# A change to a kernel

A Trainium2 kernel in raw Bass. Each change is traced through the code before it is run; then its result is given, and at the end why.

## The inputs

From the reference program:

~~~python
D_MODEL = 1024
BATCH = 1
SEQ = 512
DEPTH = 1
PLE_DIM = 256
D_FF = 2816
GM_HEADS = 4
GM_HEAD_DIM = 128
GM_WIDTH = GM_HEADS * GM_HEAD_DIM
GM_CHUNK = 128
DN_HEADS = 4
DN_HEAD_DIM = 128
DN_WIDTH = DN_HEADS * DN_HEAD_DIM
DN_CHUNK = 64
N_DIR = 2
CONV_WIDTH = 5
MIX_WIDTH = GM_WIDTH + DN_WIDTH
EPS = 1e-6
SPLITS = (GM_WIDTH, 2 * GM_WIDTH, 2 * GM_WIDTH + 3 * DN_WIDTH, 2 * GM_WIDTH + 4 * DN_WIDTH,
          2 * GM_WIDTH + 4 * DN_WIDTH + N_DIR * DN_HEADS)
IN_COLS = 2 * GM_WIDTH + 4 * DN_WIDTH + 2 * N_DIR * DN_HEADS
kernel_name = 'hybrid_gmlp_gdn_macaron_encoder'
_drawn_inputs = setup_inputs
def setup_inputs(seed: int = 0) -> dict:
    key = jax.random.key(seed)
    ks = jax.random.split(key, 32)
    f32 = jnp.float32
    L = DEPTH
    def nrm(i, shape, scale):
        return jax.random.normal(ks[i], shape, f32) * scale
    def gain(i, shape):
        return 1.0 + nrm(i, shape, 0.05)
    x = nrm(0, (BATCH, SEQ, D_MODEL), 1.0)
    p = nrm(1, (DEPTH, BATCH, SEQ, PLE_DIM), 1.0)
    a_log = jnp.log(jax.random.uniform(ks[13], (L, N_DIR, DN_HEADS), f32, 1.0, 16.0))
    dt = jnp.exp(jax.random.uniform(ks[14], (L, N_DIR, DN_HEADS), f32, math.log(1e-3), math.log(1e-1)))
    dt_bias = dt + jnp.log(-jnp.expm1(-dt))
    return {
        'x': x,
        'p': p,
        'ffn1_norm': gain(2, (L, D_MODEL)),
        'ffn1_w_gate': nrm(3, (L, D_MODEL, D_FF), D_MODEL ** -0.5),
        'ffn1_w_up': nrm(4, (L, D_MODEL, D_FF), D_MODEL ** -0.5),
        'ffn1_w_down': nrm(5, (L, D_FF, D_MODEL), D_FF ** -0.5),
        'mix_norm': gain(6, (L, D_MODEL)),
        'w_in': nrm(7, (L, D_MODEL, IN_COLS), D_MODEL ** -0.5),
        'gm_ln_g': gain(8, (L, GM_HEADS, GM_HEAD_DIM)),
        'gm_ln_b': nrm(9, (L, GM_HEADS, GM_HEAD_DIM), 0.02),
        'gm_ws': nrm(10, (L, GM_HEADS, GM_CHUNK, GM_CHUNK), GM_CHUNK ** -0.5),
        'gm_bs': 1.0 + nrm(11, (L, GM_HEADS, GM_CHUNK), 0.1),
        'dn_conv_w': nrm(12, (L, CONV_WIDTH, 3 * DN_WIDTH), CONV_WIDTH ** -0.5),
        'dn_a_log': a_log,
        'dn_dt_bias': dt_bias,
        'dn_out_norm': gain(15, (L, DN_HEAD_DIM)),
        'w_out': nrm(16, (L, MIX_WIDTH, D_MODEL), MIX_WIDTH ** -0.5),
        'ffn2_norm': gain(17, (L, D_MODEL)),
        'ffn2_w_gate': nrm(18, (L, D_MODEL, D_FF), D_MODEL ** -0.5),
        'ffn2_w_up': nrm(19, (L, D_MODEL, D_FF), D_MODEL ** -0.5),
        'ffn2_w_down': nrm(20, (L, D_FF, D_MODEL), D_FF ** -0.5),
        'ple_proj': nrm(21, (L, PLE_DIM, D_MODEL), PLE_DIM ** -0.5),
        'ple_norm': gain(22, (L, D_MODEL)),
        'ple_gate_norm': gain(23, (L, D_MODEL)),
        'ple_gate_w': nrm(24, (L, D_MODEL, D_MODEL), D_MODEL ** -0.5),
        'ple_gate_b': nrm(25, (L, D_MODEL), 0.02),
        'final_norm': gain(26, (D_MODEL,)),
    }
def setup_inputs(seed=0):
    import zlib
    import numpy as np
    out = dict(_drawn_inputs(seed))
    spreads = {}
    factors = {'gm_ln_g': 3.47,
     'gm_ln_b': 8.0,
     'dn_out_norm': 3.674,
     'ffn2_norm': 3.811,
     'ple_norm': 10.168,
     'ple_gate_norm': 25.493,
     'ple_gate_b': 60.864}
    for name, (base, spread) in spreads.items():
        noise = np.random.default_rng([zlib.crc32(name.encode()), seed]).standard_normal(out[name].shape)
        drawn = base * np.exp(spread * noise) if base else spread * noise
        out[name] = __import__('jax').numpy.asarray(drawn.astype(out[name].dtype))
    for name, factor in factors.items():
        out[name] = (out[name] * factor).astype(out[name].dtype)
    return out
~~~

## The kernel

This version passes the check below. Parts that the changes do not touch are left out, as marked.

~~~python
import concourse.bass as bass
from concourse import mybir
from contextlib import ExitStack
P = 128
D = 1024
KT = D // P
T = 512
TT = T // P
FF = 2816
FP = FF // (2 * P)
HD = 4
NJ = 16
# ... lines 13 to 17 left out
WIN = F1 + 3 * FP
WOUT = WIN + 12
# ... lines 20 to 23 left out
B = 32
NB = P // B
NI = 2 * TT * HD * NB
assert NI == P
def build(nc, io):
# ... lines 29 to 31 left out
    with ctx:
        cursor = [(nc.sbuf_base + 63) // 64 * 64]
        def sb(name, shape, dt=f32, offset=None):
            n = 1 if dt == i8 else 4
            for s in shape[1:]:
                n *= s
            if offset is None:
                offset = cursor[0]
                cursor[0] += (n + 63) // 64 * 64
            return nc.alloc_sbuf_tensor_at(name, shape, dt, offset=offset)
        def sem(name):
            return ctx.enter_context(nc.semaphore(name))
        hT = sb("hT", [P, KT, T])
        x_at = cursor[0]
        xhi = sb("xhi", [P, KT, T], f32r)
        xlo = sb("xlo", [P, KT, T], f32r)
# ... lines 48 to 50 left out
        ident = sb("ident", [P, P])
        ones = sb("ones", [P, P])
        eps = sb("eps", [P, 1])
# ... lines 54 to 58 left out
        ss = sb("ss", [P, 8])
        std = sb("std", [P, 8])
        rstd = sb("rstd", [P, 8])
# ... lines 62 to 64 left out
        rrow = sqsum
# ... lines 66 to 91 left out
        nx_at = cursor[0]
        NTm = sb("NTm", [P, 2, HD, P])
        vn = sb("vn", [P, 2, HD, P])
        svb = sb("svb", [P, 2, T], offset=nx_at + 4096)
# ... lines 96 to 102 stand in the diff
        lrs = sb("lrs", [P, 16], offset=d_at + 5504)
# ... lines 104 to 111 stand in the diff
        kkd = sb("kkd", [P, TT, HD, B], offset=uT_at)
        gsT = sb("gsT", [32, 2, P], offset=uT_at + 2048)
        Xi = sb("Xi", [P, B, B], offset=oT_at)
        Zi = sb("Zi", [P, B, B], offset=oT_at + 4096)
        prod = sb("prod", [P, 256], offset=zg_at)
# ... lines 117 to 122 left out
        Rm = sb("Rm", [P, 2, 2, HD, P], offset=x_at + 16384)
# ... lines 124 to 126 left out
        vg = sb("vg", [P, TT, T], offset=tmp_at)
# ... lines 128 to 135 left out
        eT = sb("eT", [P, KT, T])
        fbc = sb("fbc", [P, D])
        otile = sb("otile", [P, TT, D])
        fjunk = sb("fjunk", [P, TT, T])
# ... lines 140 to 142 left out
        ps = ctx.enter_context(nc.psum_tensor("ps", [P, 8, T], f32))
# ... lines 144 to 146 left out
        vec_in, bc_in, ab_in, ws_in, p_in, f_in = [sem(s) for s in ("vec_in", "bc_in", "ab_in", "ws_in", "p_in", "f_in")]
        g1_in, g1_tr, g1_done = sem("g1_in"), sem("g1_tr"), sem("g1_done")
        const_step, const_done = sem("const_step"), sem("const_done")
        xtr_done, vtr_done, hx_act, hx_dve, cols_done, ss0_done = [
            sem(s) for s in ("xtr_done", "vtr_done", "hx_act", "hx_dve", "cols_done", "ss0_done")]
        gr_done, silu_done, ur_done, gu_done, guhi_done, gulo_done = [
            sem(s) for s in ("gr_done", "silu_done", "ur_done", "gu_done", "guhi_done", "gulo_done")]
        rr_done, y_used = sem("rr_done"), sem("y_used")
        z_scaled, ab_scaled, pair_scaled = sem("z_scaled"), sem("ab_scaled"), sem("pair_scaled")
        out_done, h_done, sq_done, acc_done = [sem(s) for s in ("out_done", "h_done", "sq_done", "acc_done")]
        stats_done, std_done, rstd_done, rb_done = [sem(s) for s in ("stats_done", "std_done", "rstd_done", "rb_done")]
        xhi_done, x_ready = sem("xhi_done"), sem("x_ready")
# ... lines 159 to 172 stand in the diff
            sem(s) for s in ("grow_done", "kk_done", "kq_done", "dpre_done", "dm_done", "em_done", "pm_done", "nt_done")]
        qd_done, o_tr, o_init = sem("qd_done"), sem("o_transposed"), sem("o_init")
        t_mm, t_copy, w_mm, x_upd, wt_mm, y_upd = [sem(s) for s in ("t_mm", "t_copy", "w_mm", "x_upd", "wt_mm", "y_upd")]
        s_zero, ks_mm, r_done, v_mm, vn_done, vs_done, o_mm, s_mm, s_upd, o_acc = [
# ... lines 177 to 186 stand in the diff
        own = lambda d, b: slice(64 * d + 16 * b, 64 * d + 16 * b + 16)
        ch = lambda jj: jj if jj >= 8 else (jj + 4) % 8
        BANK = [(o + 4) % 8 for o in range(KT)]
        def square_sum(eng, E, og, o):
# ... lines 191 to 193 left out
            E.tensor_tensor(out=sqsum[:], in0=tmp[:, 0, :] if o == 1 else sqsum[:], in1=tmp[:, o % 4, :], op=ALU.add).then_inc(acc_done, 1)
# ... lines 195 to 199 left out
        def _(sp):
# ... lines 201 to 227 left out
            for t in range(TT):
                sp.dma_start(xtok[:, t, :], xv[:, t, :]).then_inc(x_in[t], 16)
# ... lines 230 to 233 left out
            for s, c0 in enumerate((0, 256)):
                load(WIN + 6 + s, (WIN + 6 + s) % 2, wi[:, c0:c0 + 256].rearrange("(k p) n -> p k n", p=P))
            for s in range(2):
                load(WIN + 8 + s, (WIN + 8 + s) % 2, wi[512 * s:512 * (s + 1), 512:1024].rearrange("(k p) n -> p k n", p=P), 512)
            for s, c0 in enumerate((2560, 2816)):
# ... lines 239 to 244 stand in the diff
                load(GATE + s, (GATE + s) % 2, col_pair(io["ple_gate_w"][0], s))
            ov = io["out"][0].rearrange("(t p) n -> p t n", p=P)
            for t in range(TT):
                sp.wait_ge(f_out, t + 1)
                sp.wait_ge(f_half, t + 1)
                sp.dma_start(ov[:, t, :], otile[:, t, :]).then_inc(stored, 16)
            sp.wait_ge(stored, 16 * TT)
        @block.gpsimd
        def _(pool):
# ... lines 254 to 277 left out
            for l in range(2):
                s = B << l
                v = lev[:, l, :, :].rearrange("p d (b e r) -> p d b e r", e=2, r=s)
                for d in range(2):
# ... lines 282 to 284 left out
                    lo = s if d == 0 else 0
                    sel(part, [[-2 * s, P // (2 * s)], [0, s]], -lo, 1, ALU.is_ge, 0.0)
                    sel(part, [[2 * s, P // (2 * s)], [0, s]], lo + s - 1, -1, ALU.is_ge, 0.0)
            pool.wait_ge(const_step, step[0])
            pool.sem_inc(const_done, 1)
            for o in range(1, KT):
                square_sum(pool, nc.gpsimd, 0, o)
# ... lines 292 to 303 stand in the diff
            pool.wait_ge(kkd_done, 16)
            pool.dma_start(io["kk_rows"], kkd[:].rearrange("p c h i -> p (c h) i")).then_inc(kk_stored, 16)
            pool.wait_ge(kk_stored, 16)
# ... lines 307 to 340 stand in the diff
                    pool.wait_ge(em_done, it + 1)
                    if pr >= 2:
                        pool.wait_ge(o_mm, it - 3)
# ... lines 344 to 348 left out
            pool.dma_start(fbc[:], io["final_norm"].rearrange("(a n) -> a n", a=1).broadcast_to([P, D])).then_inc(f_in, 16)
        @block.tensor
        def _(pe):
            mm = nc.tensor.matmul
            def three(out, whi_, wlo_, hi_, lo_, start, stop):
                mm(out, whi_, hi_, start=start, stop=False)
                mm(out, whi_, lo_, start=False, stop=False)
                return mm(out, wlo_, hi_, start=False, stop=stop)
# ... lines 357 to 460 left out
            for s in range(6):
# ... lines 462 to 473 left out
                if s == 0:
                    pe.wait_ge(ws_in, 16)
                    for h in range(HD):
# ... lines 477 to 492 stand in the diff
                        if c >= 2:
                            pe.wait_ge(kkd_done, 4 * (c - 1))
                        for h in range(HD):
                            last = mm(ps[:, 5 + c % 2, h * P:(h + 1) * P], kT[:, h, c * P:(c + 1) * P], kT[:, h, c * P:(c + 1) * P], start=True, stop=True)
                        last.then_inc(kkd_mm, 1)
                if s == 4:
# ... lines 499 to 501 left out
                    mm(ps[:, 7, 96:128], ones[:], gg, start=True, stop=True).then_inc(cum_done, 1)
# ... lines 503 to 529 left out
            for s in range(2):
                n = WIN + 10 + s
                pe.wait_ge(lo_done, n + 1)
                pe.wait_ge(ugelu, s + 1)
# ... lines 534 to 540 stand in the diff
            def heads(bank, lhs, rhs_, done, start=True, stop=True):
                for h in range(HD):
                    last = mm(ps[:, bank, h * P:(h + 1) * P], lhs(h), rhs_(h), start=start, stop=stop)
# ... lines 544 to 561 left out
            def kq(pr, x):
                c, tok = toks(pr, x)
                pe.wait_ge(nt_done, 2 * pr + x + 1)
                heads(2 + x, lambda h: kT[:, h, tok], lambda h: qT[:, h, tok], kq_done)
            def transpose_blocks(pr, x):
                pe.wait_ge(r_init, 2 * pr + x + 1)
                pe.wait_ge(em_done, 2 * pr + x + 1)
                for h in range(HD):
                    last = nc.tensor.transpose(ps[:, x, h * P:(h + 1) * P], Rm[:, pr % 2, x, h], ident[:])
                last.then_inc(o_tr, 1)
            def t_step(pr, li, x):
                if li == 0:
                    pe.wait_ge(o_init, 2 * pr + x + 1)
                else:
                    pe.wait_ge(x_upd, 2 * pr + x + 1)
                heads(x, lambda h: NTm[:, x, h], lambda h: X(pr, x)[:, h], t_mm)
            def w_step(pr, x):
                pe.wait_ge(t_copy, 4 * pr + x + 1)
                pe.wait_ge(pm_done, 2 * pr + x + 1)
                heads(2 + x, lambda h: Y(pr, x)[:, h], lambda h: Tm[:, x, h], w_mm)
# ... lines 582 to 588 left out
            def ks_step(pr, x):
                c, tok = toks(pr, x)
                pe.wait_ge(s_upd, 2 * pr - 1 + x) if pr else pe.wait_ge(s_zero, 1)
                heads(6 + x, lambda h: kT[:, h, tok], lambda h: St[:, x, h], ks_mm)
            def v_step(pr, x):
                pe.wait_ge(y_upd, 4 * pr + 3 + x)
                pe.wait_ge(r_done, 2 * pr + x + 1)
                heads(6 + x, lambda h: Y(pr, x)[:, h], lambda h: rhs[:, x, h], v_mm)
            def s_step(pr, x):
                c, tok = toks(pr, x)
                pe.wait_ge(vs_done, 2 * pr + x + 1)
                heads(6 + x, lambda h: ktok[:, c, h], lambda h: vs[:, x, h], s_mm)
            def o_step(pr, x):
                it = 2 * pr + x
# ... lines 603 to 610 left out
            both = (0, 1)
            for pr in range(TT + 1):
                sc, iv = pr - 1, pr < TT
# ... lines 614 to 616 left out
                if iv:
                    for x in both:
                        grow(pr, x)
                    if pr == 0:
# ... lines 621 to 652 stand in the diff
                        wt_step(pr, 0, x)
                    for x in both:
# ... lines 655 to 660 stand in the diff
                for k in range(k0, k1):
                    pe.wait_ge(y_ready, k + 1)
                    for f in range(2):
                        last = three(ps[:, BANK[2 * s + f], :], wcol(whi, n)[:, k, f * P:(f + 1) * P], wcol(wlo, n)[:, k, f * P:(f + 1) * P],
                                     xhi[:, k, :], xlo[:, k, :], k == 0, k == KT - 1)
# ... lines 666 to 741 left out
        def _(act):
# ... lines 743 to 802 left out
            for k in range(2, KT, 2):
                A(hT[:, k, :], ps[:, k, :], ACT.Copy).then_inc(hx_act, 1)
# ... lines 805 to 810 left out
            A(cols[:, 8:109], ps[:, 4, 0:101], ACT.Copy).then_inc(cols_done, 1)
            act.wait_ge(p_tr, 1)
            A(pTf[:], ps[:, 6:8, :], ACT.Copy).then_inc(p_copy, 1)
            ffn(0, F1)
            hi(WIN, WIN % 2)
# ... lines 816 to 821 stand in the diff
            def ktok_evac(jj):
                act.wait_ge(tok_tr, jj + 1)
                A(ktok[:, :, jj, :], ps[:, 5 + jj % 2, :].rearrange("p (c d) -> p c d", c=TT), ACT.Copy).then_inc(ktok_done, 1)
            def kkd_evac(c):
                act.wait_ge(kkd_mm, c + 1)
                for b in range(NB):
                    A(kkd[b * B:(b + 1) * B, c], ps[b * B:(b + 1) * B, 5 + c % 2, :].rearrange("p (h n) -> p h n", h=HD)[:, :, b * B:(b + 1) * B],
                      ACT.Copy).then_inc(kkd_done, 1)
            for s in range(6):
# ... lines 831 to 853 left out
                if s == 3:
                    abv = ps[:, 7, 0:64].rearrange("p (c j) -> p c j", j=16)
# ... lines 856 to 882 left out
            act.wait_ge(zi_dve, 3)
            A(Ei[:], Ei[:], ACT.Exp).then_inc(zi_exp, 1)
            act.wait_ge(kk_stored, 16)
            act.wait_ge(gin_in, 8 * 16)
            act.wait_ge(pair_scaled, 1)
            A(uT[:, 0:2, :], ps[:, 0:2, :], ACT.Gelu_apprx_tanh).then_inc(ugelu, 1)
            hi(WIN + 9, (WIN + 9) % 2)
            act.wait_ge(pair_scaled, 2)
            A(uT[:, 2:4, :], ps[:, 2:4, :], ACT.Gelu_apprx_tanh).then_inc(ugelu, 1)
            hi(WIN + 10, (WIN + 10) % 2)
            act.wait_ge(w_done, WIN + 10)
            act.wait_ge(tok_tr, 8)
# ... lines 895 to 908 stand in the diff
                for x in range(2):
                    it = 2 * pr + x
                    act.wait_ge(dpre_done, it + 1)
                    if pr:
                        act.wait_ge(qd_done, it - 1)
                    A(Em[:, x], ps4(x), ACT.Exp).then_inc(em_done, 1)
                    A(Dm[:, x], Dm[:, x], ACT.Exp).then_inc(dm_done, 1)
            def others(pr):
                for x in range(2):
                    act.wait_ge(o_tr, 2 * pr + x + 1)
                    A(Om[:, pr % 2, x], ps4(x), ACT.Copy).then_inc(o_init, 1)
# ... lines 920 to 926 left out
            def v_evac(pr):
                for x in range(2):
                    c, it = (pr, TT - 1 - pr)[x], 2 * pr + x
# ... lines 930 to 960 left out
            for h in range(HD):
                act.wait_ge(y_step, HD + h + 1)
                A(xhi[:, 4 + h, :], oT[:, h, :], ACT.Copy).then_inc(yhi_done, 1)
# ... lines 964 to 969 left out
            act.wait_ge(p_copy, 1)
            act.wait_ge(w_done, PROJ - 2)
            A(pThi[:], pTf[:], ACT.Copy).then_inc(pt_hi, 1)
            hi(PROJ, PROJ % 2)
            squares(2, G_GATE)
# ... lines 975 to 981 stand in the diff
                    act.wait_ge(e_acc, max(1, o - 4))
                A(tmp[:, o % 4, :], ps[:, BANK[o], :], ACT.Square).then_inc(e_sq, 1)
# ... lines 984 to 986 left out
            A(std[:, 4:8], ps[:, 2, 0:4], ACT.Sqrt, bias=eps[:], scale=1.0 / D).then_inc(e_std, 1)
            rows_copy(3, bank=1)
            hi(GATE + 2, GATE % 2)
            def scale_first(t):
                act.wait_ge(f_rstd, t + 1)
                A(otile[:, t, 0:T], otile[:, t, 0:T], ACT.Copy, scale=rstd[:, t:t + 1]).then_inc(f_out, 1)
            for o in range(KT):
                if o == 2:
                    hi(GATE + 3, (GATE + 1) % 2)
                if o == KT - 1:
# ... lines 997 to 1012 stand in the diff
            scale_first(TT - 1)
        @block.vector
        def _(dve):
            V = nc.vector
            stt = nc.vector.scalar_tensor_tensor
            def lo(n, p):
                dve.wait_ge(hi_done, n + 1)
                V.tensor_tensor(out=wlo[p][:], in0=raw[p][:], in1=whi[p][:].bitcast(f32), op=ALU.subtract).then_inc(lo_done, 1)
# ... lines 1021 to 1077 left out
            for k in range(4, KT):
                x_lo(0, k, G_FFN1)
            lo(F1 + 1, (F1 + 1) % 2)
# ... lines 1081 to 1088 stand in the diff
                dve.wait_ge(w_done, WIN + jj // 2 + 1)
                V.tensor_tensor(out=ps[:, jj % 4, :], in0=ps[:, jj % 4, :], in1=rrow[:], op=ALU.mult).then_inc(z_scaled, 1)
            def pair_scale(b, n, done):
                dve.wait_ge(w_done, n + 1)
                V.tensor_tensor(out=ps[:, b:b + 2, :], in0=ps[:, b:b + 2, :], in1=rrow[:].unsqueeze(1).broadcast_to([P, 2, T]),
                                op=ALU.mult).then_inc(done, 1)
# ... lines 1095 to 1106 left out
            def nkv_evac(jj):
                dve.wait_ge(tok_tr, jj - 3)
                V.tensor_tensor(out=nkv[:, :, jj - 8, :], in0=ps[:, 5 + jj % 2, :].rearrange("p (c d) -> p c d", c=TT),
                                in1=nk[:, (jj - 8) * 4:(jj - 7) * 4].unsqueeze(2).broadcast_to([P, TT, P]), op=ALU.mult).then_inc(nkv_done, 1)
            for s in range(6):
                z_scale(2 * s)
                z_scale(2 * s + 1)
# ... lines 1114 to 1119 stand in the diff
                    stt(out=aa, in0=aa, scalar=0.0, in1=ea, op0=ALU.max, op1=ALU.add).then_inc(gate_dve, 1)
                    V.tensor_scalar(s2, be, 1.0, None, ALU.add).then_inc(gate_dve, 1)
                    dve.wait_ge(gate_dve, 3)
                    V.reciprocal(be, s2).then_inc(gate_dve, 1)
                    for d in range(2):
                        last = stt(out=gg[:, 16 * d:16 * d + 16].rearrange("p (c h) -> p c h", c=TT),
                                   in0=aa.rearrange("p (c j) -> p c j", c=TT)[:, :, 4 * d:4 * d + 4], scalar=-1.0,
                                   in1=bc8[:, 16 + 4 * d:20 + 4 * d].unsqueeze(1).broadcast_to([P, TT, HD]), op0=ALU.mult, op1=ALU.mult)
                    last.then_inc(gate_dve, 1)
                    dve.wait_ge(nk_done, 1)
                    V.reciprocal(rk2, nk).then_inc(rk_step, 1)
                    dve.wait_ge(rk_step, 1)
# ... lines 1132 to 1140 stand in the diff
                if s == 4:
                    dve.wait_ge(cum_done, 1)
                    dve.wait_ge(col_act, 1)
                    V.tensor_copy(Gc, ps[:, 7, 64:96]).then_inc(col_dve, 1)
                    dve.wait_ge(col_dve, 1)
                    V.tensor_tensor(out=egd, in0=ps[:, 7, 96:128], in1=Gc, op=ALU.subtract).then_inc(col_dve, 1)
# ... lines 1147 to 1166 left out
            dve.wait_ge(gin_in, 8 * 16)
            V.tensor_scalar(gi, gi, sgn[:], None, ALU.mult).then_inc(zi_dve, 1)
            dve.wait_ge(zi_dve, 1)
            row = lambda a: a.unsqueeze(2).broadcast_to([P, B, B])
            col = lambda a: a.unsqueeze(1).broadcast_to([P, B, B])
            V.tensor_tensor(out=Ei[:], in0=row(gi), in1=col(gi), op=ALU.subtract).then_inc(zi_dve, 1)
            dve.wait_ge(zi_dve, 2)
            V.tensor_scalar(Ei[:], Ei[:], 0.0, None, ALU.min).then_inc(zi_dve, 1)
# ... lines 1175 to 1188 stand in the diff
                    if m:
                        dve.wait_ge(xi_step, 2 * m)
                    w = prod[:, 0:nr * ncol].rearrange("p (r c) -> p r c", r=nr)
                    V.tensor_tensor(out=w, in0=Zi[:, m + 1:B, m:m + 1].broadcast_to([P, nr, ncol]),
                                    in1=Xi[:, m:m + 1, 0:ncol].broadcast_to([P, nr, ncol]), op=ALU.mult).then_inc(xi_step, 1)
                    dve.wait_ge(xi_step, 2 * m + 1)
                    V.tensor_tensor(out=Xi[:, m + 1:B, 0:ncol], in0=Xi[:, m + 1:B, 0:ncol], in1=w, op=ALU.add).then_inc(
                        xi_step if m < B - 2 else xi_done, 1)
            lo(WIN + 9, (WIN + 9) % 2)
            pair_scale(2, WIN + 7, pair_scaled)
            substitute(0, 10)
            lo(WIN + 10, (WIN + 10) % 2)
# ... lines 1201 to 1214 stand in the diff
            for t in range(TT):
                for h in range(HD):
# ... lines 1217 to 1242 stand in the diff
                if pr:
                    dve.wait_ge(pm_done, it - 1)
                for h in range(HD):
                    last = stt(out=Dm[:, x, h], in0=ps[:, x, h * P:(h + 1) * P], scalar=Gc[:, q + h:q + h + 1], in1=negm[:, x, :],
                               op0=ALU.subtract, op1=ALU.add)
                last.then_inc(dpre_done, 1)
            def nt(pr, x):
                c, it, q = cell(pr, x)
                dve.wait_ge(dm_done, it + 1)
                dve.wait_ge(kk_done, it + 1)
# ... lines 1253 to 1258 left out
            def p_mul(pr, x):
                c, it, q = cell(pr, x)
# ... lines 1261 to 1272 left out
            def r_step(pr, x):
                c, it, q = cell(pr, x)
# ... lines 1275 to 1281 left out
            def vs_step(pr, x):
                c, it, q = cell(pr, x)
# ... lines 1284 to 1288 left out
            def o_out(pr, x):
                c, it, q = cell(pr, x)
# ... lines 1291 to 1297 left out
            def s_update(pr, x):
                c, it, q = cell(pr, x)
# ... lines 1300 to 1304 left out
            def y_lo(h):
                dve.wait_ge(yhi_done, h + 1)
                V.tensor_tensor(out=xlo[:, h, :], in0=uT[:, h, :], in1=xhi[:, h, :].bitcast(f32), op=ALU.subtract).then_inc(y_ready, 1)
            for pr in range(TT + 1):
                sc, iv = pr - 1, pr < TT
# ... lines 1310 to 1312 left out
                if sc >= 0:
                    for x in both:
                        r_step(sc, x)
# ... lines 1316 to 1323 stand in the diff
                if iv:
# ... lines 1325 to 1332 stand in the diff
                    y_lo(0)
                    y_lo(1)
                if sc >= 0:
                    for x in both:
                        o_out(sc, x)
# ... lines 1338 to 1353 stand in the diff
                dve.wait_ge(osq, h + 1)
                V.tensor_tensor(out=oT[:, h, :], in0=oT[:, h, :], in1=zg[:, h, :], op=ALU.mult).then_inc(y_step, 1)
            dve.wait_ge(ost, 1)
            V.tensor_scalar(misc[:, 16:32], misc[:, 16:32], EPS, None, ALU.mult).then_inc(rk_step, 1)
            dve.wait_ge(rk_step, 4)
            stt(out=misc[:, 0:16], in0=ps[:, 0, 0:16], scalar=1.0 / P, in1=misc[:, 16:32], op0=ALU.mult, op1=ALU.add).then_inc(osd, 1)
# ... lines 1360 to 1389 left out
            V.reciprocal(rstd[:, 4:8], std[:, 4:8]).then_inc(e_rstd, 1)
            dve.wait_ge(rr_done, 4)
            def gate_scale(o):
                dve.wait_ge(g_six, 1) if o == 6 else dve.wait_ge(w_done, GATE + o // 2 + 1)
                if o >= 2:
                    dve.wait_ge(ge_done, o - 1)
                V.tensor_tensor(out=sgm[:, o % 2, :], in0=ps[:, BANK[o], :], in1=rrow[:], op=ALU.mult).then_inc(gs_scaled, 1)
            gate_scale(0)
# ... lines 1398 to 1404 stand in the diff
                dve.wait_ge(sg_done, o + 1)
                dve.wait_ge(en_done, 8)
                V.tensor_tensor(out=eT[:, o, :], in0=eT[:, o, :], in1=sgm[:, o % 2, :], op=ALU.mult).then_inc(ge_done, 1)
                dve.wait_ge(ge_done, o + 1)
                V.tensor_tensor(out=hT[:, o, :], in0=hT[:, o, :], in1=eT[:, o, :], op=ALU.add).then_inc(hf_done, 1)
# ... lines 1410 to 1414 left out
                if o == 5:
                    gate_scale(6)
                    dve.wait_ge(f_in, 16)
                    dve.wait_ge(f_first, 1)
# ... lines 1419 to 1425 stand in the diff
                dve.wait_ge(f_std, t + 1)
                V.reciprocal(rstd[:, t:t + 1], std[:, t:t + 1]).then_inc(f_rstd, 1)
                dve.wait_ge(f_rstd, t + 1)
                stt(out=otile[:, t, T:D], in0=ps[:, t, :], scalar=rstd[:, t:t + 1], in1=fbc[:, T:D], op0=ALU.mult, op1=ALU.mult).then_inc(f_half, 1)
# ... lines 1430 to 1432 left out
def kernel(**inputs):
# ... lines 1434 to 1437 left out
    arrays, io = {}, {}
    for name in _INS:
        a = np.ascontiguousarray(inputs[name])
        arrays[f"in_{name}"] = a
        io[name] = nc.dram_tensor(f"in_{name}", a.shape, mybir.dt.from_np(a.dtype), kind="ExternalInput").ap()
    io["out"] = nc.dram_tensor("out_0", (1, T, D), mybir.dt.float32, kind="ExternalOutput").ap()
    io["kk_rows"] = nc.dram_tensor("kk_rows", (P, TT * HD, B), mybir.dt.float32, kind="Internal").ap()
    io["inv_rows"] = nc.dram_tensor("inv_rows", (P, B, B), mybir.dt.float32, kind="Internal").ap()
# ... lines 1446 to 1448 left out
~~~

## The check

Each version is built for the chip and then run in the instruction-level simulator with its race detector on. The run must end, and the outputs must be finite and agree with the reference within bounds. A version can fail by a data race, a semaphore race, a deadlock, NaN or inf, wrong values, a read of memory that it has not written, or a refusal by the build. The simulator fills memory that was never written with NaN and refuses most reads of bytes that still belong to an earlier tile. The race detector takes semaphore waits and drains, with what follows from them, as order. Queue order serves between TensorE's matmuls and transposes, except in the row-tile case below; on another engine it does not order a compute instruction's write after an earlier compute instruction's read, whatever the distance. It also counts as data races, when nothing orders them, two engines on one PSUM bank and 32-partition quadrant, reads included; two matmuls from different row tiles of one tiling mode into one bank and quadrant; and two Pool instructions in which different Q7 cores both read or both write the same 16 partitions, the cores being counted from each operand's start partition. A wait on an engine's compute instruction covers its earlier compute instructions. Most reads of SBUF or PSUM bytes last written under another tensor's name are refused, padding included.

## Change 1, to the kernel above

~~~diff
--- before.py
+++ after.py
@@ -96,7 +96,10 @@
         d_at = cursor[0]
         Dm = sb("Dm", [P, 2, HD, P])
         Em = sb("Em", [P, 2, HD, P])
-        wab = sb("wab", [P, KT * 16], offset=d_at)
+        wab = sb("wab", [P, 240], offset=d_at)
+        wabhi = sb("wabhi", [P, 240], f32r, offset=d_at + 960)
+        wablo = sb("wablo", [P, 240], f32r, offset=d_at + 1920)
+        abT = sb("abT", [16, T], offset=d_at + 2880)
         bns = sb("bns", [P, 16, 6], offset=d_at + 4928)
         mv = sb("mv", [P, 16, 2], offset=d_at + 5312)
         lsd = sb("lsd", [P, 16], offset=d_at + 5440)
@@ -104,8 +107,8 @@
         t_at = cursor[0]
         Tm = sb("Tm", [P, 2, HD, P])
         wsraw = sb("wsraw", [P, HD, P], offset=t_at)
-        lng = sb("lng", [P, T], offset=t_at)
-        lnb = sb("lnb", [P, T], offset=t_at + 2048)
+        lng = sb("lng", [P, T], offset=nx_at + 4096)
+        lnb = sb("lnb", [P, T], offset=nx_at + 6144)
         wsT = sb("wsT", [P, HD, P])
         xb = sb("xb", [P, 2, TT, HD, B])
         bsb = sb("bsb", [P, T])
@@ -159,14 +162,14 @@
         conv_tap, conv_done, zact_done, zsq_done, qk_stat, tok_tr, ktok_done, nkv_done = [
             sem(s) for s in ("conv_tap", "conv_done", "zact_done", "zsq_done", "qk_stat", "tok_tr", "ktok_done", "nkv_done")]
         nk_done, rk_step = sem("nk_done"), sem("rk_step")
-        ab_mm = sem("ab_mm")
+        wab_hi, wab_step, ab_mm, ab_tr = [sem(s) for s in ("wab_hi", "wab_step", "ab_mm", "ab_tr")]
         gate_act, gate_dve, cum_done, col_act, col_dve = [sem(s) for s in ("gate_act", "gate_dve", "cum_done", "col_act", "col_dve")]
         vgelu, ln_step, ln_sd, ln_done, ws_tr, ws_done, ugelu, sv_done, gm_step, gm_done = [
             sem(s) for s in ("vgelu", "ln_step", "ln_sd", "ln_done", "ws_tr", "ws_done", "ugelu", "sv_done", "gm_step", "gm_done")]
         zg_done = sem("zg_done")
         tap0 = sem("tap0")
-        kkd_mm, kkd_done, gs_tr, gs_done, kin_in, gin_in, zi_dve, zi_exp, xi_init, xi_step, xi_done = [
-            sem(s) for s in ("kkd_mm", "kkd_done", "gs_tr", "gs_done", "kin_in", "gin_in", "zi_dve", "zi_exp", "xi_init", "xi_step", "xi_done")]
+        kkd_mm, kkd_done, gs_tr, gs_done, kin_in, gin_in, zi_dve, zi_exp, xi_step, xi_done = [
+            sem(s) for s in ("kkd_mm", "kkd_done", "gs_tr", "gs_done", "kin_in", "gin_in", "zi_dve", "zi_exp", "xi_step", "xi_done")]
         kk_stored, inv_stored = sem("kk_stored"), sem("inv_stored")
         xb_in, r_zero, r_init = sem("xb_in"), sem("r_zero"), sem("r_init")
         grow_done, kk_done, kq_done, dpre_done, dm_done, em_done, pm_done, nt_done = [
@@ -177,10 +180,10 @@
             sem(s) for s in ("s_zero", "ks_mm", "r_done", "v_mm", "vn_done", "vs_done", "o_mm", "s_mm", "s_upd", "o_acc")]
         osq, ost, osd, oscale, orow, y_step, yhi_done, y_ready = [
             sem(s) for s in ("osq", "ost", "osd", "oscale", "orow", "y_step", "yhi_done", "y_ready")]
-        p_tr, p_copy, pt_hi, pt_lo, e_mm, e_copy, e_sq, e_acc = [
-            sem(s) for s in ("p_tr", "p_copy", "pt_hi", "pt_lo", "e_mm", "e_copy", "e_sq", "e_acc")]
+        p_tr, p_copy, pt_hi, pt_lo, e_mm, e_sq, e_acc = [
+            sem(s) for s in ("p_tr", "p_copy", "pt_hi", "pt_lo", "e_mm", "e_sq", "e_acc")]
         e_stats, e_std, e_rstd, e_rb, en_done, gs_scaled = [sem(s) for s in ("e_stats", "e_std", "e_rstd", "e_rb", "en_done", "gs_scaled")]
-        f_first, g_six, f_mul, f_sq0, f_bias, f_half = [sem(s) for s in ("f_first", "g_six", "f_mul", "f_sq0", "f_bias", "f_half")]
+        f_first, g_six, f_mul, f_bias, f_half = [sem(s) for s in ("f_first", "g_six", "f_mul", "f_bias", "f_half")]
         sg_done, ge_done, hf_done, f_tr, f_ss, f_std, f_rstd, f_out, stored = [
             sem(s) for s in ("sg_done", "ge_done", "hf_done", "f_tr", "f_ss", "f_std", "f_rstd", "f_out", "stored")]
         block = ctx.enter_context(nc.Block())
@@ -239,6 +242,14 @@
                 load(WIN + 10 + s, (WIN + 10 + s) % 2, wi[:, c0:c0 + 256].rearrange("(k p) n -> p k n", p=P))
             for s in range(4):
                 load(WOUT + s, (WOUT + s) % 2, col_pair(io["w_out"][0], s))
+                if s == 1:
+                    sp.wait_ge(xi_done, 1)
+                    sp.dma_start(io["inv_rows"], Xi[:]).then_inc(inv_stored, 16)
+                    sp.wait_ge(inv_stored, 16)
+                    for d in range(2):
+                        for b in range(NB):
+                            sp.dma_start(xb[b * B:(b + 1) * B, d].rearrange("j c h i -> j (c h) i"),
+                                         io["inv_rows"][own(d, b)].rearrange("q j i -> j q i")).then_inc(xb_in, 16)
             ffn(F2, io["ffn2_w_gate"][0], io["ffn2_w_up"][0], io["ffn2_w_down"][0])
             load(PROJ, PROJ % 2, row_pair(io["ple_proj"][0], 0), D)
             for s in range(4):
@@ -292,12 +303,11 @@
             pool.wait_ge(w_done, WIN)
             pool.wait_ge(gulo_done, FP)
             pool.dma_start(wsraw[:], io["gm_ws"][0].rearrange("h i j -> i h j")).then_inc(ws_in, 16)
-            pool.dma_start(wab[:].rearrange("p (k n) -> p k n", n=16),
+            pool.dma_start(wab[:, 0:128].rearrange("p (k n) -> p k n", n=16),
                            io["w_in"][0][:, 3072:3088].rearrange("(k p) n -> p k n", p=P)).then_inc(ab_in, 16)
             pool.dma_start(bc8[:, 0:8], io["dn_dt_bias"].rearrange("a h d -> a (h d)").broadcast_to([P, 8])).then_inc(bc_in, 16)
             pool.dma_start(bc8[:, 8:16], io["dn_a_log"].rearrange("a h d -> a (h d)").broadcast_to([P, 8])).then_inc(bc_in, 16)
             pool.dma_start(bsb[:], io["gm_bs"].rearrange("a h d -> a (h d)").broadcast_to([P, T])).then_inc(bc_in, 16)
-            pool.wait_ge(ws_tr, 1)
             pool.dma_start(lng[:], io["gm_ln_g"].rearrange("a h d -> a (h d)").broadcast_to([P, T])).then_inc(bc_in, 16)
             pool.dma_start(lnb[:], io["gm_ln_b"].rearrange("a h d -> a (h d)").broadcast_to([P, T])).then_inc(bc_in, 16)
             nc.gpsimd.memset(St[:], 0.0).then_inc(s_zero, 1)
@@ -307,34 +317,21 @@
             for d in range(2):
                 for b in range(NB):
                     pool.dma_start(Zi[own(d, b)], io["kk_rows"][b * B:(b + 1) * B].rearrange("j q i -> q j i")).then_inc(kin_in, 16)
-            pool.wait_ge(xi_done, 1)
-            pool.dma_start(io["inv_rows"], Xi[:]).then_inc(inv_stored, 16)
-            pool.wait_ge(inv_stored, 16)
-            for d in range(2):
-                for b in range(NB):
-                    pool.dma_start(xb[b * B:(b + 1) * B, d].rearrange("j c h i -> j (c h) i"),
-                                   io["inv_rows"][own(d, b)].rearrange("q j i -> j q i")).then_inc(xb_in, 16)
             pool.wait_ge(w_done, WOUT)
             pool.wait_ge(zsq_done, 8)
-            def blocks(pr):
+            def zero_blocks(pr):
                 for x in range(2):
-                    c, it = (pr, TT - 1 - pr)[x], 2 * pr + x
-                    if it:
-                        pool.wait_ge(r_init, it)
                     if pr >= 2:
-                        pool.wait_ge(v_mm, it - 3)
+                        pool.wait_ge(v_mm, 2 * pr + x - 3)
                     nc.gpsimd.memset(Rm[:, pr % 2, x], 0.0).then_inc(r_zero, 1)
-                    if pr == 0 and x == 0:
-                        pool.wait_ge(xb_in, 16 * 8)
-                    pool.wait_ge(r_zero, it + 1)
-                    for b in range(NB):
-                        last = nc.gpsimd.tensor_copy(Rm[b * B:(b + 1) * B, pr % 2, x, :, b * B:(b + 1) * B], xb[b * B:(b + 1) * B, x, c])
-                    last.then_inc(r_init, 1)
-            blocks(0)
+            zero_blocks(0)
+            pool.wait_ge(ln_step, 34)
+            nc.gpsimd.tensor_tensor(out=vg[:], in0=vg[:], in1=lng[:].unsqueeze(1).broadcast_to([P, TT, T]), op=ALU.mult).then_inc(ln_step, 1)
+            pool.wait_ge(ln_step, 35)
+            nc.gpsimd.tensor_tensor(out=vg[:], in0=vg[:], in1=lnb[:].unsqueeze(1).broadcast_to([P, TT, T]), op=ALU.add).then_inc(ln_done, 1)
             for pr in range(TT):
                 if pr < TT - 1:
-                    blocks(pr + 1)
-                pool.wait_ge(r_init, min(2 * pr + 4, 8))
+                    zero_blocks(pr + 1)
                 for x in range(2):
                     c = pr if x == 0 else TT - 1 - pr
                     it = 2 * pr + x
@@ -477,16 +474,18 @@
                         last = nc.tensor.transpose(ps[:, 7, h * P:(h + 1) * P], wsraw[:, h], ident[:])
                     last.then_inc(ws_tr, 1)
                 if s == 1:
-                    pe.wait_ge(ab_in, 16)
+                    pe.wait_ge(wab_step, 2)
                     pe.wait_ge(ws_done, 1)
-                    for c in range(TT):
-                        for k in range(KT):
-                            w = wab[:, k * 16:(k + 1) * 16]
-                            mm(ps[:, 7, c * 16:(c + 1) * 16], xhi[:, k, c * P:(c + 1) * P].bitcast(f32), w, start=(k == 0), stop=False)
-                            last = mm(ps[:, 7, c * 16:(c + 1) * 16], xlo[:, k, c * P:(c + 1) * P].bitcast(f32), w, start=False, stop=(k == KT - 1))
+                    for k in range(KT):
+                        last = three(ps[:, 7, :], wabhi[:, k * 16:k * 16 + P], wablo[:, k * 16:k * 16 + P], xhi[:, k, :], xlo[:, k, :], k == 0, k == KT - 1)
                     last.then_inc(ab_mm, 1)
                 if s >= 1:
                     qkv_post(s - 1)
+                if s == 2:
+                    pe.wait_ge(ab_scaled, 1)
+                    for c in range(TT):
+                        last = nc.tensor.transpose(ps[:, 7, c * 16:(c + 1) * 16], abT[:, c * P:(c + 1) * P], ident[0:16, 0:16])
+                    last.then_inc(ab_tr, 1)
                 if s in (3, 4):
                     pe.wait_ge(ktok_done, 4)
                     for c in (2 * s - 6, 2 * s - 5):
@@ -534,7 +533,7 @@
                 col_slot(n, 2 * s, 2 * s + 1)
             def spatial():
                 pe.wait_ge(ln_done, 1)
-                for h in range(HD):
+                for h in (2, 3, 0, 1):
                     for c in range(TT):
                         last = mm(ps[:, 4 + h, c * P:(c + 1) * P], vg[:, c, h * P:(h + 1) * P], wsT[:, h], start=True, stop=True)
                     last.then_inc(sv_done, 1)
@@ -621,32 +620,32 @@
                         pe.wait_ge(zg_done, 2)
                     for x in both:
                         kk(pr, x)
-                if pr == 0:
-                    spatial()
+                if pr == 1:
+                    pe.wait_ge(gm_done, 2)
+                if sc >= 0:
+                    for x in both:
+                        ks_step(sc, x)
+                if iv:
+                    for x in both:
+                        transpose_blocks(pr, x)
+                if sc >= 0:
+                    for x in both:
+                        v_step(sc, x)
+                if iv:
+                    for x in both:
+                        kq(pr, x)
+                    for x in both:
+                        t_step(pr, 0, x)
+                if 0 <= sc < TT - 1:
+                    for x in both:
+                        s_step(sc, x)
+                if iv:
+                    for x in both:
+                        w_step(pr, x)
                 if pr == 1:
                     pe.wait_ge(gm_done, 4)
                 if sc >= 0:
                     for x in both:
-                        ks_step(sc, x)
-                if iv:
-                    for x in both:
-                        transpose_blocks(pr, x)
-                if sc >= 0:
-                    for x in both:
-                        v_step(sc, x)
-                if iv:
-                    for x in both:
-                        kq(pr, x)
-                    for x in both:
-                        t_step(pr, 0, x)
-                if 0 <= sc < TT - 1:
-                    for x in both:
-                        s_step(sc, x)
-                if iv:
-                    for x in both:
-                        w_step(pr, x)
-                if sc >= 0:
-                    for x in both:
                         o_step(sc, x)
                 if iv:
                     for x in both:
@@ -655,6 +654,8 @@
                         t_step(pr, 1, x)
                     for x in both:
                         wt_step(pr, 1, x)
+                if pr == 0:
+                    spatial()
             def out_part(s, k0, k1):
                 n = WOUT + s
                 pe.wait_ge(lo_done, n + 1)
@@ -816,6 +817,9 @@
             squares(0, G_MIX)
             hi(WIN + 1, (WIN + 1) % 2)
             norm_std(1)
+            act.wait_ge(ab_in, 16)
+            act.wait_ge(wab_step, 1)
+            A(wabhi[:], wab[:], ACT.Copy).then_inc(wab_hi, 1)
             act.wait_ge(ws_tr, 1)
             A(wsT[:], ps[:, 7, :].rearrange("p (h n) -> p h n", h=HD), ACT.Copy).then_inc(ws_done, 1)
             rows_copy(1)
@@ -895,14 +899,14 @@
             hi(WIN + 11, (WIN + 11) % 2)
             for t in range(TT):
                 A(vg[:, t, :], ps[:, 4 + t, :], ACT.Gelu_apprx_tanh, scale=rstd[:, t:t + 1]).then_inc(vgelu, 1)
-            act.wait_ge(ln_step, 17)
-            A(lsd[:], mv[:, :, 1], ACT.Sqrt, bias=eps[:]).then_inc(ln_sd, 1)
             hi(WOUT, WOUT % 2)
             act.wait_ge(xi_done, 1)
             act.wait_ge(pair_scaled, 3)
             A(zg[:, 0:2, :], ps[:, 0:2, :], ACT.Silu).then_inc(zg_done, 1)
             act.wait_ge(pair_scaled, 4)
             A(zg[:, 2:4, :], ps[:, 2:4, :], ACT.Silu).then_inc(zg_done, 1)
+            act.wait_ge(ln_step, 17)
+            A(lsd[:], mv[:, :, 1], ACT.Sqrt, bias=eps[:]).then_inc(ln_sd, 1)
             def ps4(b):
                 return ps[:, b, :].rearrange("p (h n) -> p h n", h=HD)
             def decays(pr):
@@ -975,7 +979,7 @@
             hi(GATE, GATE % 2)
             for o in range(KT):
                 act.wait_ge(e_mm, o + 1) if o < KT - 1 else act.wait_ge(w_done, PROJ + 1)
-                A(eT[:, o, :], ps[:, BANK[o], :], ACT.Copy).then_inc(e_copy, 1)
+                A(eT[:, o, :], ps[:, BANK[o], :], ACT.Copy)
                 if o < 4:
                     act.wait_ge(acc_done, 18 + o)
                 else:
@@ -997,16 +1001,15 @@
                     act.wait_ge(f_first, 1)
                     for t in range(TT):
                         act.wait_ge(f_mul, t + 1)
-                        A(fjunk[:, t, :], ps[:, 4 + t, :], ACT.Square, accum_out=ss[:, t:t + 1]).then_inc(f_sq0, 1)
+                        A(fjunk[:, t, :], ps[:, 4 + t, :], ACT.Square, accum_out=ss[:, t:t + 1]).then_inc(f_ss, 1)
                 act.wait_ge(gs_scaled, o + 1)
                 A(sgm[:, o % 2, :], sgm[:, o % 2, :], ACT.Sigmoid, bias=cols[:, B_GATE + o:B_GATE + o + 1]).then_inc(sg_done, 1)
             act.wait_ge(f_bias, 1)
             A(std[:, 4:8], fb[:], ACT.Sqrt)
             for t in range(TT):
                 act.wait_ge(f_tr, t + 1)
-                act.wait_ge(f_sq0, t + 1)
                 A(fjunk[:, t, :], ps[:, t, :], ACT.Square, accum_out=ss[:, 4 + t:5 + t]).then_inc(f_ss, 1)
-                act.wait_ge(f_ss, t + 1)
+                act.wait_ge(f_ss, TT + t + 1)
                 A(std[:, t:t + 1], ss[:, 4 + t:5 + t], ACT.Sqrt, bias=fb[:, t:t + 1], scale=1.0 / D).then_inc(f_std, 1)
                 if t:
                     scale_first(t - 1)
@@ -1081,8 +1084,11 @@
             ffn(0, F1)
             dve.wait_ge(cols_done, 1)
             residual(0, WIN - 1, 0.5, G_MIX)
+            V.memset(wab[:, 128:240], 0.0).then_inc(wab_step, 1)
             lo(WIN + 1, (WIN + 1) % 2)
             row_scale(1)
+            dve.wait_ge(wab_hi, 1)
+            V.tensor_tensor(out=wablo[:], in0=wab[:], in1=wabhi[:].bitcast(f32), op=ALU.subtract).then_inc(wab_step, 1)
             dve.wait_ge(rr_done, 2)
             taps = [0]
             def z_scale(jj):
@@ -1114,6 +1120,9 @@
                 conv(2 * s)
                 lo(WIN + s + 2, (WIN + s) % 2)
                 conv(2 * s + 1)
+                if s == 1:
+                    dve.wait_ge(ab_mm, 1)
+                    V.tensor_tensor(out=abT[:], in0=ps[0:16, 7, :], in1=rrow[0:16, :], op=ALU.mult).then_inc(ab_scaled, 1)
                 if s == 3:
                     abv = ps[:, 7, 0:64].rearrange("p (c j) -> p c j", j=16)
                     dve.wait_ge(gate_act, 5)
@@ -1132,9 +1141,7 @@
                     V.tensor_tensor(out=rk2, in0=rk2, in1=rk2, op=ALU.mult).then_inc(rk_step, 1)
                 if s == 2:
                     abv = ps[:, 7, 0:64].rearrange("p (c j) -> p c j", j=16)
-                    dve.wait_ge(ab_mm, 1)
-                    V.tensor_tensor(out=abv, in0=abv, in1=rstd[:, 0:4].unsqueeze(2).broadcast_to([P, TT, 16]), op=ALU.mult).then_inc(ab_scaled, 1)
-                    dve.wait_ge(ab_scaled, 1)
+                    dve.wait_ge(ab_tr, 1)
                     dve.wait_ge(bc_in, 80)
                     V.tensor_tensor(out=aa.rearrange("p (c j) -> p c j", j=8), in0=abv[:, :, 0:8],
                                     in1=bc8[:, 0:8].unsqueeze(1).broadcast_to([P, TT, 8]), op=ALU.add).then_inc(gate_dve, 1)
@@ -1175,14 +1182,12 @@
             dve.wait_ge(kin_in, 8 * 16)
             V.tensor_tensor(out=Zi[0:64], in0=Zi[0:64], in1=col(si)[0:64], op=ALU.mult)
             V.tensor_tensor(out=Zi[64:P], in0=Zi[64:P], in1=row(si)[64:P], op=ALU.mult).then_inc(zi_dve, 1)
-            V.memset(Xi[:], 0.0).then_inc(xi_init, 1)
-            dve.wait_ge(xi_init, 1)
-            V.memset(Xi[:].rearrange("p r c -> p (r c)")[:, 0:B * B:B + 1], 1.0).then_inc(xi_init, 1)
+            V.memset(Xi[:], 0.0).then_inc(zi_dve, 1)
+            dve.wait_ge(zi_dve, 5)
+            V.memset(Xi[:].rearrange("p r c -> p (r c)")[:, 0:B * B:B + 1], 1.0).then_inc(zi_dve, 1)
             dve.wait_ge(zi_exp, 1)
-            dve.wait_ge(zi_dve, 4)
             V.tensor_tensor(out=Zi[:], in0=Zi[:], in1=Ei[:], op=ALU.mult).then_inc(zi_dve, 1)
-            dve.wait_ge(zi_dve, 5)
-            dve.wait_ge(xi_init, 2)
+            dve.wait_ge(zi_dve, 7)
             def substitute(m0, m1):
                 for m in range(m0, m1):
                     nr, ncol = B - 1 - m, m + 1
@@ -1201,14 +1206,17 @@
             substitute(10, 22)
             lo(WIN + 11, (WIN + 11) % 2)
             substitute(22, B - 1)
+            pair_scale(0, WIN + 10, pair_scaled)
             dve.wait_ge(vgelu, 4)
             for t in range(TT):
                 for h in range(HD):
                     V.bn_stats(bns[:, t * 4 + h, :], vg[:, t, h * P:(h + 1) * P]).then_inc(ln_step, 1)
+            pair_scale(2, WIN + 11, pair_scaled)
             dve.wait_ge(ln_step, 16)
             for q in range(16):
                 last = V.bn_aggr(mv[:, q, :], bns[:, q, :])
             last.then_inc(ln_step, 1)
+            lo(WOUT, WOUT % 2)
             dve.wait_ge(ln_sd, 1)
             V.reciprocal(lrs[:], lsd[:]).then_inc(ln_step, 1)
             dve.wait_ge(ln_step, 18)
@@ -1217,26 +1225,27 @@
                     q = t * 4 + h
                     V.tensor_scalar(vg[:, t, h * P:(h + 1) * P], vg[:, t, h * P:(h + 1) * P], mv[:, q, 0:1], lrs[:, q:q + 1],
                                     ALU.subtract, ALU.mult).then_inc(ln_step, 1)
-            pair_scale(0, WIN + 10, pair_scaled)
-            dve.wait_ge(ln_step, 34)
-            V.tensor_tensor(out=vg[:], in0=vg[:], in1=lng[:].unsqueeze(1).broadcast_to([P, TT, T]), op=ALU.mult).then_inc(ln_step, 1)
-            pair_scale(2, WIN + 11, pair_scaled)
-            dve.wait_ge(ln_step, 35)
-            V.tensor_tensor(out=vg[:], in0=vg[:], in1=lnb[:].unsqueeze(1).broadcast_to([P, TT, T]), op=ALU.add).then_inc(ln_done, 1)
-            lo(WOUT, WOUT % 2)
             def gmlp_out(h):
-                dve.wait_ge(sv_done, h + 1)
-                if h >= 2:
-                    dve.wait_ge(gm_done, h - 1)
+                i = (h + 2) % 4
+                dve.wait_ge(sv_done, i + 1)
+                if i >= 2:
+                    dve.wait_ge(gm_done, i - 1)
                 V.tensor_tensor(out=svb[:, h % 2, :].rearrange("p (c i) -> p c i", c=TT), in0=ps[:, 4 + h, :].rearrange("p (c i) -> p c i", c=TT),
                                 in1=bsb[:, h * P:(h + 1) * P].unsqueeze(1).broadcast_to([P, TT, P]), op=ALU.add).then_inc(gm_step, 1)
-                dve.wait_ge(gm_step, h + 1)
+                dve.wait_ge(gm_step, i + 1)
                 V.tensor_tensor(out=uT[:, h, :], in0=uT[:, h, :], in1=svb[:, h % 2, :], op=ALU.mult).then_inc(gm_done, 1)
             ps4 = lambda b: ps[:, b, :].rearrange("p (h n) -> p h n", h=HD)
             both = (0, 1)
             def cell(pr, x):
                 c = (pr, TT - 1 - pr)[x]
                 return c, 2 * pr + x, x * 16 + c * 4
+            def init_blocks(pr, x):
+                c, it, q = cell(pr, x)
+                dve.wait_ge(r_zero, it + 1)
+                dve.wait_ge(xb_in, 16 * 2 * NB)
+                for b in range(NB):
+                    last = V.tensor_copy(Rm[b * B:(b + 1) * B, pr % 2, x, :, b * B:(b + 1) * B], xb[b * B:(b + 1) * B, x, c])
+                last.then_inc(r_init, 1)
             def decay_args(pr, x):
                 c, it, q = cell(pr, x)
                 dve.wait_ge(grow_done, it + 1)
@@ -1316,8 +1325,8 @@
                 if iv:
                     for x in both:
                         nt(pr, x)
-                    if pr == 0:
-                        lo(WOUT + 1, (WOUT + 1) % 2)
+                    for x in both:
+                        init_blocks(pr, x)
                 if sc >= 0:
                     for x in both:
                         vs_step(sc, x)
@@ -1325,8 +1334,6 @@
                     for x in both:
                         p_mul(pr, x)
                 if iv:
-                    if pr == 0:
-                        gmlp_out(0)
                     for x in both:
                         x_update(pr, x)
                 if sc == TT - 1:
@@ -1338,16 +1345,14 @@
                         if sc < TT - 1:
                             s_update(sc, x)
                 if iv:
-                    if pr == 0:
-                        gmlp_out(1)
                     for x in both:
                         y_update(pr, 0, x)
-                    if pr == 0:
-                        gmlp_out(2)
                     for x in both:
                         y_update(pr, 1, x)
                     if pr == 0:
-                        gmlp_out(3)
+                        lo(WOUT + 1, (WOUT + 1) % 2)
+                        for h in (2, 3, 0, 1):
+                            gmlp_out(h)
             y_lo(2)
             y_lo(3)
             for h in range(HD):
@@ -1398,7 +1403,7 @@
             gate_scale(1)
             lo(GATE + 2, GATE % 2)
             dve.wait_ge(e_rb, 1)
-            dve.wait_ge(e_copy, 8)
+            dve.wait_ge(e_sq, 8)
             for o in range(KT):
                 stt(out=eT[:, o, :], in0=eT[:, o, :], scalar=cols[:, G_PLE + o:G_PLE + o + 1], in1=ps[:, 3, :], op0=ALU.mult, op1=ALU.mult).then_inc(en_done, 1)
             for o in range(KT):
@@ -1419,7 +1424,7 @@
                     for t in range(TT):
                         V.tensor_tensor(out=otile[:, t, 0:T], in0=ps[:, 4 + t, :], in1=fbc[:, 0:T], op=ALU.mult).then_inc(f_mul, 1)
                 if o == 6:
-                    dve.wait_ge(f_sq0, 4)
+                    dve.wait_ge(f_ss, TT)
                     V.tensor_scalar(fb[:], ss[:, 0:4], 1.0 / D, EPS, ALU.mult, ALU.add).then_inc(f_bias, 1)
                     gate_scale(7)
             for t in range(TT):
~~~

### Trace

1. The diff, hunk by hunk.
   - `wab` grows to 240 columns; `wabhi`, `wablo` and `abT` join it inside Dm/Em.
   - `lng`/`lnb` move from `t_at` to `nx_at + 4096`.
   - Semaphores: `xi_init`, `e_copy` and `f_sq0` go; `wab_hi`, `wab_step` and `ab_tr` come. The number is unchanged.
   - SP takes over the `inv_rows` store and the `xb` loads.
   - Pool drops its wait on `ws_tr`, keeps the `Rm` memsets, loses the block copies and gains the LayerNorm gain and bias.
   - PE computes ab weight-stationary into bank 7, transposes it at s == 2, and runs `spatial` at the end of pr 0 in head order 2, 3, 0, 1.
   - ACT writes `wabhi`, and takes `lsd` after the `zg` Silus.
   - DVE takes the memset of the `wab` tail, `wablo`, `abT`, the `zi_dve` renumbering, earlier pair scales, `init_blocks`, and `gmlp_out` after the y updates.
   - The tail merges `e_copy` into `e_sq` and `f_sq0` into `f_ss`.

2. Bytes. `wab` is 0–960, `wabhi` 960–1920, `wablo` 1920–2880, `abT` 2880 + 2048 = 4928, where `bns` starts. Nothing overlaps. The last weight slice, k = 7, is columns 112:240, exactly the width. With slice start 16k, output rows 0–15 hold the true ab columns. Rows 16–127 hold products with other groups' weights or zeros; they are finite and unread, because DVE takes `ps[0:16, 7, :]`.

3. Who fills `wab` before `A(wabhi[:], wab[:], ...)`? Columns 0:128 come from DMA (`ab_in` 16), and 128:240 from the DVE memset (`wab_step` 1). ACT waits on both. DVE's `wablo` waits `wab_hi` 1, so it inherits the DMA as well. PE waits `wab_step` 2. Both halves are f32r, as are `xhi` and `xlo`. Output is 512 fp32, one bank, start only at k = 0.

4. Can that prologue hang? ACT has issued `norm_std(1)` before waiting for `ab_in`, and Pool's DMA follows its waits on `w_done` and `gulo_done`. DVE's wait on `wab_hi` follows `row_scale(1)`, and the memset precedes both. PE's s == 0 work needs none of it. No cycle appears.

5. Bank 7. The ws transposes are evacuated at `ws_done` 1, for which PE waits before ab. DVE reads after `ab_mm` 1 and increments `ab_scaled`; PE waits for that before transposing into columns 0:64; DVE then waits `ab_tr` 1 before `abv`. Input [16, 128] with `ident[0:16, 0:16]` gives [128, 16], which is legal.
   At s = 1 DVE's `z_scale` and `conv` need PE's slot, which precedes ab. At s = 2 PE's slot uses `lo(WIN + 2)`, issued at s = 0. The scale by `rrow[0:16]` is per token along the free axis, the same factor as the old `rstd` per partition.
   Whether `qkv_post` or ACT's gate reads touch bank 7 under some other wait lies in left-out lines.

6. Later owners of those bytes. Dm is written by DVE, which waited `ab_mm` and `ab_tr`. Em is written by ACT after `dpre_done`, a DVE increment after those waits and after every use of `bns`, `mv` and `lrs`. Ordered.

7. `lng`/`lnb` now cover `nx_at` 4096–8192, shared with `vn` and `svb`. Pool reads them after `ln_step` 34, and DVE had waited `bc_in` 80, the total of five DMAs, before that. `svb` is first written after `sv_done`, which follows `ln_done`. Could `vn` at pr 1 overwrite `svb` while heads 0 and 1 are pending, with PE waiting only for `gm_done` 2? `v_step(0)` waits `r_done`, and DVE issues `r_step(0)` after all four `gmlp_out` calls. That increment covers them, so `vn` comes later.

8. `ln_step`: 16 bn_stats, 17 aggregate, 18 reciprocal, then 16 normalisations make 34. Pool alone makes 35, after waiting 34, so no other increment can meet that wait. Pool's add waits 35 before rereading `vg`. Both operands are SBUF, so GpSimd may take them.

9. ACT's `lsd` now stands behind `pair_scaled` 3 and 4. DVE issues both pair scales before waiting `ln_sd`, and `lo(WOUT)` follows ACT's `hi(WOUT)`. `w_done` WIN + 12 needs `lo(WIN + 11)`, already issued. This does not hang.

10. `zi_dve`: 1 gi, 2 Ei, 3 min, 4 Zi, 5 memset, 6 diagonal, 7 product. The diagonal waits 5; the product follows that wait, so it sees 4; substitution waits 7 and covers 6. ACT's wait for 3 is unchanged.

11. SP loads WOUT + 1 once its raw slot is free, which needs `lo(WIN + 11)`, issued before the last substitution; then it waits `xi_done`. The store is waited in full before the reads. Eight loads give 128, and `init_blocks` waits 16·2·4 = 128. Writes to `oT` over Xi come from DVE after that wait. Behind the waits on `xi_done` and `inv_stored`, load WOUT + 2 needs only `lo(WOUT)`. No cycle.

12. `Rm`. Pool's memsets count `r_zero` 1, 2 for pr 0 and 3, 4 for pr 1; `init_blocks` waits it + 1, then increments `r_init` in the same order PE expects. For pr = 2, x = 1, Pool waits `v_mm` 2, from `v_step(0)` at PE's pr 1. That needs `em_done` 4, and so `qd_done` 2 from Pool's iteration 0, already past. For pr = 3 the wait is 4, one round later. The first memset no longer follows `xi_done`, but `w_done` WOUT ends every projection read of `xlo`, whose bytes `Rm` takes. The removed Pool waits on `r_init` ordered the Pool copies, which have gone.

13. pr 0 on PE and DVE. PE finishes `wt_step(0, 1)` and then `spatial`; DVE finishes `y_update(0, 1)` before waiting `sv_done`. Banks go 6, 7, 4, 5, and `gmlp_out` uses i = 0..3 for h = 2, 3, 0, 1. At i = 2 it waits `gm_done` 1, freeing `svb[0]`. At pr 1, ks, v and s use banks 6 and 7 after `gm_done` 2, and `o_step` comes after 4. The body of `o_step` and the kk bank are left out. The old order already had `spatial` in banks 4–7 while the t, w and wt steps ran.

14. Tail. Each eT copy precedes its Square on ACT, so `e_sq` 8 covers all eight copies. `f_ss` reaches 4 with the first squares, which DVE awaits; the second set makes 5–8, and ACT waits `TT + t + 1`. Rewriting `fjunk` follows `f_bias`, which DVE issued after `f_ss` 4, so the squares are ordered.

15. No fault was found in the printed lines. The riskiest new access is the reuse of bank 7, PE to DVE to PE to DVE. Per the Trainium skill's PSUM page it must be guarded by bank and quadrant, and `pe.wait_ge(ab_scaled, 1)` with `dve.wait_ge(ab_tr, 1)` closes it. What remains open is the left-out users of bank 7 and of Pool's qd. The forecast is a pass.

Verdict before the run: it passes the check (chance of passing: 82 in 100).

### Result

The version passed the check.

## Why change 1 passed

A near version failed with a data race:

~~~text
RaceCondition: Single-core race (core 0)
WRITE(Tm_101) without proper synchronization with prior op READ(lng_103) which is Pool instruction #58, but this WRITE is only synchronized with Pool instructions through #57.
Prior Instruction I-423 :  PL TensorTensor wait:S[ln_step]>=34 out=[dt.float32@vg_121_set:[[2048, 128], [1, 2048]]] in=[dt.float32@vg_121_set:[[2048, 128], [1, 2048]], dt.float32@lng_103_set:[[512, 128], [0, 4], [1, 512]]] op=AluOpType.mult  update:S[ln_step]++1
[cut]
~~~

From that version to this one:

~~~diff
--- before.py
+++ after.py
@@ -108,6 +108,6 @@
         Tm = sb("Tm", [P, 2, HD, P])
         wsraw = sb("wsraw", [P, HD, P], offset=t_at)
-        lng = sb("lng", [P, T], offset=t_at)
-        lnb = sb("lnb", [P, T], offset=t_at + 2048)
+        lng = sb("lng", [P, T], offset=nx_at + 4096)
+        lnb = sb("lnb", [P, T], offset=nx_at + 6144)
         wsT = sb("wsT", [P, HD, P])
         xb = sb("xb", [P, 2, TT, HD, B])
@@ -309,5 +309,4 @@
             pool.dma_start(bc8[:, 8:16], io["dn_a_log"].rearrange("a h d -> a (h d)").broadcast_to([P, 8])).then_inc(bc_in, 16)
             pool.dma_start(bsb[:], io["gm_bs"].rearrange("a h d -> a (h d)").broadcast_to([P, T])).then_inc(bc_in, 16)
-            pool.wait_ge(ws_tr, 1)
             pool.dma_start(lng[:], io["gm_ln_g"].rearrange("a h d -> a (h d)").broadcast_to([P, T])).then_inc(bc_in, 16)
             pool.dma_start(lnb[:], io["gm_ln_b"].rearrange("a h d -> a (h d)").broadcast_to([P, T])).then_inc(bc_in, 16)
~~~

One place that can break is the storage of `lng` and `lnb`, because Pool now reads them late, after `ln_step` 34. In the near version they lay at `t_at`, under `Tm`. Its message names that pair: the write of `Tm_101` was synchronized only through Pool #57, while #58, the multiply waiting `S[ln_step]>=34`, reads `lng_103`. The writer's line is left out.

In the starting kernel both also lay at `t_at`, but DVE read them itself, and `spatial()`, with `pe.wait_ge(ln_done, 1)`, stood before `t_step` and `w_step`. The change moves the reads to Pool and `spatial()` to the end of pair 0, so that wait likely no longer precedes the `Tm` write.

`lng = sb("lng", [P, T], offset=nx_at + 4096)` and `lnb` at `nx_at + 6144` keep it right: they share bytes 4096–8192 with `svb` and `vn`. `svb` is written after `sv_done`, which PE raises after `ln_done`, and that increment covers both Pool reads. `vn` follows `r_step(0)`, issued after the four `gmlp_out` calls. Besides `Tm`, only `wsraw` is left at `t_at`, and the `lng` and `lnb` loads no longer write there, so dropping `pool.wait_ge(ws_tr, 1)` exposes no read of `wsraw`. The rule, from the check text: a write must be ordered after another engine's earlier reads of the same bytes by semaphore waits, with what follows from them.

On a chip. No chip run of this version is shown, and a pass in the simulator leaves that open.

The trace in hindsight. The forecast was right. Step 7 decided it: it followed `lng`/`lnb` into the bytes of `svb` and `vn` and closed them by `sv_done` after `ln_done` and by `r_done`. It did not say that the move also frees `Tm`, the hazard the near run shows, nor why the `ws_tr` wait could go; step 15 ranked bank 7 as riskiest instead. Steps 5 and 13 left users of bank 7, the `o_step` body and the kk bank open, and step 15 Pool's qd; steps 7 and 11 rest partly on left-out writers of `vn`, `oT` and the load waits. The pass settles these for the simulator only.

To carry over. When a read of a buffer moves to another engine, and a wait that followed it moves later, list every tensor sharing its bytes and find the semaphore chain from the new last read to each one's first write.
